# A change to a kernel

A Trainium2 kernel in Tile for eight cores. Each change is traced through the code before it is run; then its result is given, and at the end why.

## The inputs

From the reference program:

~~~python
D_MODEL = 1024
BATCH = 1
SEQ = 512
DEPTH = 2
N_MIXERS = 2
HEAD_DIM = 64
N_HEADS = D_MODEL // HEAD_DIM
FOX_HEADS = N_HEADS
DSA_Q_HEADS = N_HEADS
DSA_KV_HEADS = 4
GROUP = DSA_Q_HEADS // DSA_KV_HEADS
IDX_HEADS = 8
IDX_DIM = 64
TOPK_MAX = 256
Q_BLOCK = 128
D_FF = 2816
CONV_WIDTH = 3
EPS = 1e-6
FORGET_BIAS = 3.0
N_FOX_LAYERS = (DEPTH + 1) // 2
N_DSA_LAYERS = DEPTH // 2
FOX_IN = 3 * FOX_HEADS * HEAD_DIM + FOX_HEADS
DSA_QW = DSA_Q_HEADS * HEAD_DIM
DSA_KVW = DSA_KV_HEADS * HEAD_DIM
DSA_SPLITS = [DSA_QW, DSA_QW + DSA_KVW, DSA_QW + 2 * DSA_KVW,
              DSA_QW + 2 * DSA_KVW + IDX_HEADS * IDX_DIM,
              DSA_QW + 2 * DSA_KVW + IDX_HEADS * IDX_DIM + IDX_DIM]
DSA_IN = DSA_SPLITS[-1] + IDX_HEADS
kernel_name = 'hybrid_fox_dsa_convffn'
_drawn_inputs = setup_float32
def setup_float32(seed: int = 0) -> dict:
    key = jax.random.key(0)
    ks = jax.random.split(key, 24)
    f32 = jnp.float32
    def dense(k, shape, fan_in, mult=1.0):
        return jax.random.normal(k, shape, f32) * (mult * fan_in ** -0.5)
    def gain(k, shape):
        return 1.0 + 0.02 * jax.random.normal(k, shape, f32)
    return {
        'x': jax.random.normal(ks[0], (BATCH, SEQ, D_MODEL), f32),
        'c': jax.random.normal(ks[1], (BATCH, D_MODEL), f32),
        'w_ada': dense(ks[2], (DEPTH, D_MODEL, 6 * D_MODEL), D_MODEL, 0.5),
        'b_ada': 0.01 * jax.random.normal(ks[3], (DEPTH, 6 * D_MODEL), f32),
        'g_norm_mix': gain(ks[4], (DEPTH, D_MODEL)),
        'g_norm_ffn': gain(ks[5], (DEPTH, D_MODEL)),
        'fox_w_in': dense(ks[6], (N_FOX_LAYERS, D_MODEL, FOX_IN), D_MODEL),
        'fox_b_f': FORGET_BIAS + 0.1 * jax.random.normal(ks[7], (N_FOX_LAYERS, FOX_HEADS), f32),
        'fox_g_q': gain(ks[8], (N_FOX_LAYERS, HEAD_DIM)),
        'fox_g_k': gain(ks[9], (N_FOX_LAYERS, HEAD_DIM)),
        'fox_w_out': dense(ks[10], (N_FOX_LAYERS, FOX_HEADS * HEAD_DIM, D_MODEL), FOX_HEADS * HEAD_DIM),
        'dsa_w_in': dense(ks[11], (N_DSA_LAYERS, D_MODEL, DSA_IN), D_MODEL),
        'dsa_g_q': gain(ks[12], (N_DSA_LAYERS, HEAD_DIM)),
        'dsa_g_k': gain(ks[13], (N_DSA_LAYERS, HEAD_DIM)),
        'dsa_g_kidx': gain(ks[14], (N_DSA_LAYERS, IDX_DIM)),
        'dsa_w_out': dense(ks[15], (N_DSA_LAYERS, DSA_QW, D_MODEL), DSA_QW),
        'ffn_w_up': dense(ks[16], (DEPTH, D_MODEL, 2 * D_FF), D_MODEL),
        'ffn_conv_w': dense(ks[17], (DEPTH, CONV_WIDTH, D_FF), CONV_WIDTH),
        'ffn_conv_b': 0.01 * jax.random.normal(ks[18], (DEPTH, D_FF), f32),
        'ffn_w_down': dense(ks[19], (DEPTH, D_FF, D_MODEL), D_FF),
    }
def setup_float32(seed=0):
    import zlib
    import numpy as np
    out = dict(_drawn_inputs(seed))
    spreads = {}
    factors = {'g_norm_ffn': 3.821,
     'fox_b_f': 28.328,
     'fox_g_q': 7.79,
     'fox_g_k': 6.145,
     'dsa_g_q': 33.493,
     'dsa_g_k': 31.774,
     'dsa_g_kidx': 10.534,
     'ffn_conv_b': 5.371}
    for name, (base, spread) in spreads.items():
        noise = np.random.default_rng([zlib.crc32(name.encode()), seed]).standard_normal(out[name].shape)
        drawn = base * np.exp(spread * noise) if base else spread * noise
        out[name] = __import__('jax').numpy.asarray(drawn.astype(out[name].dtype))
    for name, factor in factors.items():
        out[name] = (out[name] * factor).astype(out[name].dtype)
    return out
def setup_inputs():
    return {k: jnp.asarray(v).astype(jnp.bfloat16) for k, v in setup_float32(0).items()}
~~~

## The kernel

This version passes the check below. Lines that stand in the diff are not repeated here, as marked.

~~~python
import numpy as np
import ml_dtypes
import concourse.bass as bass
from concourse import mybir
from concourse.kernels.custom_comms.mesh import tile_mesh_allgather_device, tile_mesh_alltoall_device
G = [list(range(8))]
ALL8 = ("core_a", "core_b", "hbm")
BF = mybir.dt.bfloat16
FH = mybir.dt.float16
F32 = mybir.dt.float32
ACT = mybir.ActivationFunctionType
ALU = mybir.AluOpType
AX = mybir.AxisListType
NEG = -1.0e30
def input_shard_spec():
    return {
        "c": (None, ALL8),
        "w_ada": (None, ALL8, None),
        "fox_b_f": (None, ALL8),
        "ffn_conv_w": (None, None, ALL8),
        "ffn_conv_b": (None, ALL8),
        "ffn_w_down": (None, ALL8, None),
    }
def _split3(v):
    v = np.asarray(v, np.float32)
    out = []
    for _ in range(3):
        p = v.astype(ml_dtypes.bfloat16)
        out.append(p)
        v = (v - p.astype(np.float32)).astype(np.float32)
    return out
def _constants():
    r = np.arange(128)
    ident = (r[:, None] == r[None, :]).astype(np.float32)
    blk = ((r[:, None] // 64) == (r[None, :] // 64)).astype(np.float32)
    stack2 = ((r[:, None] % 64) == np.arange(64)[None, :]).astype(np.float32)
    fh = np.concatenate([ident, np.ones((128, 128)), blk, stack2], 1).astype(np.float16)
    triu = (r[:, None] <= r[None, :]).astype(np.float32)
    causal = np.where(r[None, :] > r[:, None], NEG, 0.0)
    idst = ((r[:, None] % 64) == (r[None, :] % 64)).astype(np.float32)
    k = np.arange(512)
    khi, klo = (k // 2 * 2).astype(np.float32), (k % 2).astype(np.float32)
    krow = np.zeros((128, 512), np.float32)
    krow[0:3] = khi
    krow[3:6] = klo
    slopes = np.exp2(-8.0 * np.arange(1, 17, dtype=np.float32) / 16).astype(np.float32)
    arow = np.zeros((128, 8 * 128), np.float32)
    for j in range(2):
        for b in range(2):
            for pr in range(2):
                t = (j * 2 + b) * 2 + pr
                for i in range(2):
                    head = 8 * j + 4 * b + 2 * pr + i
                    for n, p in enumerate(_split3(slopes[head])):
                        cols = slice(t * 128 + i * 64, t * 128 + i * 64 + 64)
                        arow[n, cols] = float(p)
                        arow[3 + n, cols] = float(p)
    bf = np.concatenate([ident, np.ones((128, 128)), triu, causal, idst, krow, arow], 1).astype(ml_dtypes.bfloat16)
    sela = np.zeros((128, 128), np.float32)
    selb = np.zeros((128, 128), np.float32)
    for m in range(128):
        sela[m % 64, m] = 1
        selb[64 + m % 64, m] = 1
    f32 = np.concatenate([sela, selb], 1).astype(np.float32)
    kk = np.arange(512)[None, :]
    qq = np.arange(512)[:, None]
    cm = np.where(kk > qq, np.float32(NEG), (-kk * np.float32(1e-30)).astype(np.float32)).astype(np.float32)
    return fh, bf, f32, cm
def kernel(tc, ins, outs):
    nc = tc.nc
    out = outs[0]
# ... lines 72 to 78 stand in the diff
    from contextlib import ExitStack
    with ExitStack() as es:
        cp = es.enter_context(tc.sbuf_pool(name="cst", bufs=1))
        wk = es.enter_context(tc.sbuf_pool(name="wk", bufs=2))
        pa = es.enter_context(tc.psum_pool(name="pa", bufs=6))
        pb = es.enter_context(tc.psum_pool(name="pb", bufs=2))
        def T1(shape, dt, name, tag=None, bufs=None):
            if tag is None:
                return cp.tile(shape, dt, name=name)
            return cp.tile(shape, dt, name=name, tag=tag, bufs=bufs or 1)
        def EX(name, shape=(128, 8, 512), dt=FH):
            return T1(list(shape), dt, name, "ex", 2)
        def PA():
            return pa.tile([128, 512], F32, name="pa", tag="pa")
        def PB(dt=FH):
# ... lines 94 to 172 stand in the diff
        V.tensor_copy(gains[:], pg[:, 0:5])
        V.tensor_scalar(out=gains[:, 0:1], in0=gains[:, 0:1], scalar1=0.125, scalar2=None, op0=ALU.mult)
        V.tensor_scalar(out=gains[:, 2:3], in0=gains[:, 2:3], scalar1=0.125, scalar2=None, op0=ALU.mult)
# ... lines 176 to 223 stand in the diff
            p2 = PA()
            mm(p2[:], blkh, sq[:])
            rs = wk.tile([128, 512], F32, name="rs", tag="rs")
# ... lines 227 to 251 stand in the diff
        S.activation(out=le[:], in_=le[:], func=ACT.Exp, scale=-1.0)
# ... lines 253 to 258 stand in the diff
                V.tensor_copy(dst(n), r[:])
                if n < 2:
                    r2 = wk.tile([128, 4, 2], F32, name="spl", tag="spl")
                    V.tensor_tensor(out=r2[:], in0=r[:], in1=dst(n), op=ALU.subtract)
                    r = r2
        lfp = T1([128, 4, 3, 2], BF, "lfp")
        split3(lf, lambda n: lfp[:, :, n, :])
        ps = PA()
        for t in range(4):
            for t2 in range(t + 1):
                mm(ps[:, t * 6:t * 6 + 6], triu if t2 == t else oneb, lfp[:, t2, :, :].rearrange("p a b -> p (a b)"), t2 == 0, t2 == t)
        ncum = T1([128, 4, 2], F32, "ncum")
        V.tensor_reduce(out=ncum[:], in_=ps[:, 0:24].rearrange("p (t a b) -> p t b a", t=4, a=3), op=ALU.add, axis=AX.X, negate=True)
        cpt = T1([128, 4, 64], BF, "cpt")
        V.memset(cpt[:], 0.0)
        cv = cpt[:].rearrange("p t (h n) -> p t h n", h=2)
        split3(ncum, lambda n: cv[:, :, :, n])
        pk = PB(BF)
        for t in range(4):
            PE.transpose(pk[0:64, t * 128:(t + 1) * 128], cpt[:, t, :], idb)
        augk = T1([64, 512], BF, "augk")
        V.tensor_copy(augk[:], pk[0:64, 0:512])
        def softmax_tile(ps, n):
            nm = wk.tile([128, 1], F32, name="nm", tag="nm", bufs=4)
            V.tensor_reduce(out=nm[:], in_=ps, op=ALU.max, axis=AX.X, negate=True)
            p = wk.tile([128, 512], FH, name="pe", tag="pe", bufs=2)
            sm = wk.tile([128, 1], F32, name="sm", tag="sm", bufs=4)
            S.activation(out=p[:, 0:n], in_=ps, func=ACT.Exp, bias=nm[:], accum_out=sm[:])
            rc = wk.tile([128, 1], F32, name="rc", tag="rc", bufs=4)
            V.reciprocal(out=rc[:], in_=sm[:])
# ... lines 289 to 294 stand in the diff
        ptx = [ptx2[:, h, :, :] for h in range(2)]
        for t in range(4):
            n = (t + 1) * 128
            for h in range(2):
                hs = slice(64 * h, 64 * h + 64)
                ps = PA()
                mm(ps[:, 0:n], qn[hs, t * 128:n], kn[hs, 0:n], True, False)
                mm(ps[:, 0:n], oneb[32 * h:32 * h + 3, :], augk[32 * h:32 * h + 3, 0:n], False, False)
                mm(ps[:, t * 128:n], idb, caus, False, True)
                pn = softmax_tile(ps[:, 0:n], n)
                pt = PB()
                for kb in range(t + 1):
                    PE.transpose(pt[:, kb * 128:kb * 128 + 128], pn[:, kb * 128:kb * 128 + 128], idh)
                dst = ptx[h][:, 0:t + 1, t * 128:n]
                src = pt[:, 0:n].rearrange("p (k q) -> p k q", q=128)
                if h == 0:
                    V.tensor_copy(dst, src)
                else:
                    S.copy(out=dst, in_=src)
                for kb in range(t + 1):
                    mm(po[hs, t * 128:n], vf[:, kb, hs], ptx[h][:, kb, t * 128:n], kb == 0, kb == t)
# ... lines 316 to 340 stand in the diff
            return xnew
        ps = PA()
# ... lines 343 to 349 stand in the diff
            S.activation(out=sq[:], in_=xt[:], func=ACT.Square)
            ps = PA()
            for t in range(4):
                mm(ps[:, t:t + 1], sq[:, t * 128:(t + 1) * 128], oneb[:, 0:1])
            part = T1([128, 4], F32, "sp" + name)
            V.tensor_copy(part[:], ps[:, 0:4])
            allp = T1([128, 8, 4], F32, "sa" + name)
            tile_mesh_allgather_device(tc, allp[:], part[:], "R p f -> S p R f", replica_groups=G)
            ug = EX("ug" + name)
            tile_mesh_allgather_device(tc, ug[:], u[:], "R p f -> S p R f", replica_groups=G)
            ms = wk.tile([128, 4], F32, name="ms", tag="ms")
            V.tensor_reduce(out=ms[:], in_=allp[:].rearrange("p r n -> p n r"), op=ALU.add, axis=AX.X)
            ri = wk.tile([128, 4], F32, name="ri", tag="ri")
            rsqrt_small(ri[:], ms[:], 1.0 / 1024, epsc[:, 0:1])
            dg = wk.tile([128, 4, 128], FH, name="dg", tag="dg", bufs=1)
            ps = PA()
            for t in range(4):
                V.tensor_scalar(out=dg[:, t, :], in0=idh, scalar1=ri[:, t:t + 1], scalar2=None, op0=ALU.mult)
# ... lines 368 to 373 stand in the diff
                V.tensor_tensor(out=t_[:], in0=ug[:, c, :], in1=rbc[:], op=ALU.mult)
                if c % 2 == 0:
                    V.tensor_scalar(out=h[:, c, :], in0=t_[:], scalar1=mod[:, shcol + c:shcol + c + 1], scalar2=None, op0=ALU.add)
# ... lines 377 to 401 stand in the diff
                for j, (o, w) in enumerate(FM):
                    mm(ps[:], wdn[l][0:w, j, s * 128:(s + 1) * 128], at[0:w, j, :], j == 0, j == 2)
                if s % 2 == 0:
# ... lines 405 to 428 stand in the diff
        ho = [hod[:, c, 0, :] for c in range(8)]
        kin = T1([128, 512], FH, "kin")
        ps = PA()
        for c in range(8):
            mm(ps[:], wki[:, c, :], h[:, c, :], c == 0, c == 7)
        normheads(ps[:], kin[:], gains[:, 4:5])
        qiT = T1([128, 4, 64], FH, "qiT")
        ps = PA()
        for m in range(4):
            for c in range(8):
                mm(ps[:, m * 64:m * 64 + 64], wds[:, c, 1536 + m * 128:1536 + (m + 1) * 128], ho[c], c == 0, c == 7)
        S.copy(out=qiT[:].rearrange("p m q -> p (m q)"), in_=ps[:, 0:256])
        ps = PA()
        for c in range(8):
            mm(ps[:, 0:8], hod[:, c, :, :].rearrange("p b q -> p (b q)"), wds[:, c, 2112:2120], c == 0, c == 7)
        w2 = T1([128, 4], F32, "w2")
        wsc = float(8 ** -0.5 * 64 ** -0.5)
        pw = ps[:, 0:8].rearrange("p (a b) -> p a b", b=2)
        for b in range(2):
            V.tensor_scalar(out=w2[64 * b:64 * b + 64, :], in0=pw[64 * b:64 * b + 64, :, b], scalar1=wsc, scalar2=None, op0=ALU.mult)
        wsel = T1([128, 4, 64], FH, "wsel")
        for m in range(4):
            V.tensor_scalar(out=wsel[:, m, :], in0=stk, scalar1=w2[:, m:m + 1], scalar2=None, op0=ALU.mult)
        psc = PA()
        rel = T1([128, 4, 512], FH, "rel", "w6")
        for m in range(4):
            ps = PA()
            for b in range(2):
                sl_ = slice(64 * b, 64 * b + 64)
                mm(ps[sl_, :], qiT[sl_, m, :], kin[sl_, :])
            if m % 2 == 0:
                S.activation(out=rel[:, m, :], in_=ps[:], func=ACT.Relu)
            else:
                V.tensor_scalar(out=rel[:, m, :], in0=ps[:], scalar1=0.0, scalar2=None, op0=ALU.max)
        for b in range(2):
            for m in range(4):
                mm(psc[64 * b:64 * b + 64, 0:256], wsel[:, m, :], rel[:, m, b * 256:(b + 1) * 256], m == 0, m == 3)
        sc0 = T1([128, 256], F32, "sc0")
        V.tensor_tensor(out=sc0[:], in0=psc[:, 0:256], in1=cmt[:], op=ALU.add)
        scw = T1([128, 256], F32, "scw")
        top = T1([128, 128], F32, "top")
        cur = sc0
        for r in range(16):
            V.max(out=top[:, r * 8:(r + 1) * 8], in_=cur[:])
            if r < 15:
                V.match_replace(out=scw[:], in_to_replace=top[:, r * 8:(r + 1) * 8], in_values=cur[:], imm_value=-3.0e38)
                cur = scw
        kn1 = T1([128, 2, 512], FH, "kn1")
        for j in range(2):
            ps = PA()
            for c in range(8):
                mm(ps[:], wds[:, c, 1024 + j * 128:1024 + (j + 1) * 128], h[:, c, :], c == 0, c == 7)
            normheads(ps[:], kn1[:, j, :], gains[:, 3:4])
        qn1 = T1([128, 8, 64], FH, "qn1")
        ps = PA()
        for j in range(2):
            for i in range(4):
                t = j * 4 + i
                for c in range(8):
                    for b in range(2):
                        hd = (8 * j + 4 * b + i) * 64
                        mm(ps[64 * b:64 * b + 64, t * 64:t * 64 + 64], wds[:, c, hd:hd + 64], ho[c], c == 0, c == 7)
        normheads(ps[:], qn1[:].rearrange("p t q -> p (t q)"), gains[:, 2:3])
        v1 = T1([128, 4, 256], FH, "v1")
        for t in range(4):
            ps = PA()
            for c in range(8):
                mm(ps[:, 0:256], h[:, c, t * 128:(t + 1) * 128], wds[:, c, 1280:1536], c == 0, c == 7)
            S.copy(out=v1[:, t, :], in_=ps[:, 0:256])
        ps = PA()
        mm(ps[:, 0:128], f32c[:, 0:128], top[:])
        mm(ps[:, 128:256], f32c[:, 128:256], top[:])
        ab = T1([128, 128], F32, "ab")
        V.tensor_copy(ab[:], ps[:, 0:128])
        mx = T1([128, 128], F32, "mx")
        V.tensor_tensor(out=mx[:], in0=ps[:, 128:256][:, ::-1], in1=ab[:], op=ALU.max)
        th = T1([128, 1], F32, "th")
        V.tensor_reduce(out=th[:], in_=mx[:], op=ALU.min, axis=AX.X)
        V.tensor_scalar(out=th[:], in0=th[:], scalar1=-1e29, scalar2=None, op0=ALU.max)
        mb = T1([128, 512], BF, "mb")
        T.memset(mb[:], 0.0)
        for b in range(2):
            hs = slice(64 * b, 64 * b + 64)
            V.tensor_scalar(out=mb[hs, b * 256:(b + 1) * 256], in0=sc0[hs, :], scalar1=th[hs, :], scalar2=NEG, op0=ALU.is_lt, op1=ALU.mult)
        po = PA()
        for j in range(2):
            for b in range(2):
                hs = slice(64 * b, 64 * b + 64)
                pT = wk.tile([128, 4, 256], FH, name="pT", tag="pT")
                for pr in range(2):
                    t = (j * 2 + b) * 2 + pr
                    ps = PA()
                    mm(ps[:], qn1[hs, j * 4 + 2 * pr:j * 4 + 2 * pr + 2, :].rearrange("p i q -> p (i q)"), kn1[hs, j, :], True, False)
                    mm(ps[:], arow[:, t * 128:(t + 1) * 128], krow, False, False)
                    mm(ps[:], idst, mb[:], False, True)
                    pn = softmax_tile(ps[:], 512)
                    pt = PB()
                    for kb in range(4):
                        PE.transpose(pt[:, kb * 128:kb * 128 + 128], pn[:, kb * 128:kb * 128 + 128], idh)
                    dst = pT[:, :, pr * 128:(pr + 1) * 128]
                    src = pt[:, 0:512].rearrange("p (k q) -> p k q", q=128)
                    if pr == 0:
                        V.tensor_copy(dst, src)
                    else:
                        S.copy(out=dst, in_=src)
                for kb in range(4):
                    mm(po[hs, j * 256:(j + 1) * 256], v1[:, kb, (2 * j + b) * 64:(2 * j + b + 1) * 64], pT[:, kb, :], kb == 0, kb == 3)
        oT1 = T1([128, 512], FH, "oT1")
        V.tensor_copy(oT1[:], po[:])
        og1 = EX("og1")
        tile_mesh_allgather_device(tc, og1[:], oT1[:], "R p f -> S p R f", replica_groups=G)
        ps = PA()
        ogv = og1[:].rearrange("p r (t q) -> p r t q", q=64)
# ... lines 542 to 548 stand in the diff
        for t in range(4):
            PE.transpose(pt[:, t * 128:(t + 1) * 128], xb[:, t * 128:(t + 1) * 128], idb)
        xq = T1([128, 4, 128], BF, "xq")
        V.tensor_copy(xq[:].rearrange("p t f -> p (t f)"), pt[:, 0:512])
        fin = EX("fin", (128, 4, 8, 128), BF)
        tile_mesh_allgather_device(tc, fin[:], xq[:], "R p t f -> S p t R f", replica_groups=G)
        nc.sync.dma_start(out=out[0].rearrange("(t p) f -> p t f", p=128), in_=fin[:].rearrange("p t r f -> p t (r f)"))
~~~

## The check

Each version is built for the chip and then run in the instruction-level simulator with its race detector on. The run must end, and the outputs must be finite and agree with the reference within bounds. A version can fail by a data race, a semaphore race, a deadlock, NaN or inf, wrong values, a read of memory that it has not written, or a refusal by the build. The simulator fills memory that was never written with NaN and refuses most reads of bytes that still belong to an earlier tile. Tile gives a tile its slot at its first write; tiles of one tag take their slots in the order in which the code first writes them, while other ready work may be reordered; a deadlock over slots is found when the kernel is built.

## Change 1, to the kernel above

~~~diff
--- before.py
+++ after.py
@@ -72,7 +72,8 @@
     V, S, T, PE = nc.vector, nc.scalar, nc.gpsimd, nc.tensor
     c_fh, c_bf, c_f32, c_cm = _constants()
     d_fh = nc.inline_tensor(c_fh, name="cst_fh")
-    d_bf = nc.inline_tensor(c_bf, name="cst_bf")
+    d_bf = nc.inline_tensor(np.ascontiguousarray(c_bf[:, 0:640]), name="cst_bf")
+    d_ka = nc.inline_tensor(np.ascontiguousarray(c_bf[:, 640:2176]), name="cst_ka")
     d_f32 = nc.inline_tensor(c_f32, name="cst_f32")
     d_cm = nc.inline_tensor(c_cm, name="cst_cm")
     FM = ((0, 128), (128, 128), (256, 96))
@@ -94,79 +95,157 @@
             return pb.tile([128, 1024], dt, name="pb", tag="pb")
         spid = nc.sync.partition_id()
         vpid = nc.vector.partition_id()
+        S.preload_act_table_set("silu_and_others")
         cc0 = T1([128, 1], BF, "cc0")
         S.dma_start(out=cc0[:], in_=ins["c"][:, :].rearrange("o p -> p o"))
         wada = T1([128, 2, 6144], BF, "wada", "w24")
         nc.sync.dma_start(out=wada[:, 0, 0:2048], in_=ins["w_ada"][0, :, 0:2048])
         xin = ins["x"][0]
         xn = EX("xn", (128, 4, 1024), BF)
-        xh = EX("xh", (128, 4, 1024), FH)
-        for t in range(4):
-            nc.sync.dma_start(out=xn[:, t, :], in_=xin[t * 128:(t + 1) * 128, :])
         fh = T1([128, 448], FH, "fh")
         S.dma_start(out=fh[:], in_=d_fh[:, :])
-        bf = T1([128, 640 + 512 + 1024], BF, "bf")
-        S.dma_start(out=bf[:], in_=d_bf[:, :])
         vr = T1([128, 128], BF, "vr")
         S.dma_start(out=vr[0:96, :], in_=ins["b_ada"][:, :].rearrange("l (g p) -> (l g) p", p=128))
         S.dma_start(out=vr[96:112, :], in_=ins["g_norm_mix"][:, :].rearrange("l (g p) -> (l g) p", p=128))
         S.dma_start(out=vr[112:128, :], in_=ins["g_norm_ffn"][:, :].rearrange("l (g p) -> (l g) p", p=128))
-        gr = T1([5, 128], BF, "gr")
+        for t in range(4):
+            nc.sync.dma_start(out=xn[:, t, :], in_=xin[t * 128:(t + 1) * 128, :])
+        bf = T1([128, 640], BF, "bf")
+        S.dma_start(out=bf[:], in_=d_bf[:, :])
+        wfox = T1([128, 8, 386], BF, "wfox", "w6")
+        fsrc = ins["fox_w_in"][0].rearrange("(c p) n -> p c n", p=128)
+        nc.sync.dma_start(out=wfox[:, :, 256:384], in_=fsrc[:, :, bass.ds(spid * 128 + 2048, 128)])
+        nc.sync.dma_start(out=wfox[:, :, 384:386], in_=fsrc[:, :, bass.ds(spid * 2 + 3072, 2)])
+        gr = T1([5, 2, 64], BF, "gr")
         for n, k in enumerate(["fox_g_q", "fox_g_k", "dsa_g_q", "dsa_g_k", "dsa_g_kidx"]):
-            S.dma_start(out=gr[n:n + 1, 0:64], in_=ins[k][:, :])
-            S.dma_start(out=gr[n:n + 1, 64:128], in_=ins[k][:, :])
+            S.dma_start(out=gr[n:n + 1, :, :], in_=ins[k][0:1, :].unsqueeze(1).to_broadcast([1, 2, 64]))
         bfv = T1([128, 2], BF, "bfv")
         S.dma_start(out=bfv[:], in_=ins["fox_b_f"][0:1, :].to_broadcast([128, 2]))
+        for n in range(2):
+            nc.sync.dma_start(out=wfox[:, :, n * 128:(n + 1) * 128], in_=fsrc[:, :, bass.ds(spid * 128 + n * 1024, 128)])
         cvr = T1([8, 352], BF, "cvr")
         S.dma_start(out=cvr[0:6, :], in_=ins["ffn_conv_w"][:, :, :].rearrange("l t f -> (l t) f"))
         S.dma_start(out=cvr[6:8, :], in_=ins["ffn_conv_b"][:, :])
-        wfox = T1([128, 8, 386], BF, "wfox", "w6")
-        fsrc = ins["fox_w_in"][0].rearrange("(c p) n -> p c n", p=128)
-        for n in range(3):
-            nc.sync.dma_start(out=wfox[:, :, n * 128:(n + 1) * 128], in_=fsrc[:, :, bass.ds(spid * 128 + n * 1024, 128)])
-        nc.sync.dma_start(out=wfox[:, :, 384:386], in_=fsrc[:, :, bass.ds(spid * 2 + 3072, 2)])
-        nc.sync.dma_start(out=wada[:, 0, 2048:6144], in_=ins["w_ada"][0, :, 2048:6144])
         xo = T1([128, 4, 128], BF, "xo")
-        nc.sync.dma_start(out=xo[:], in_=xin[:, bass.ds(spid * 128, 128)].rearrange("(t p) f -> p t f", p=128))
-        nc.sync.dma_start(out=wada[:, 1, :], in_=ins["w_ada"][1, :, :])
         wfo = T1([128, 8, 128], BF, "wfo", "wo")
-        nc.sync.dma_start(out=wfo[:], in_=ins["fox_w_out"][0].rearrange("(c p) n -> p c n", p=128)[:, :, bass.ds(spid * 128, 128)])
         wff = [T1([128, 8 * 704 + 3072], BF, "wff0")]
         wup, wdn = [], []
+        wds = T1([128, 8, 2120], BF, "wds")
+        ka = T1([128, 1536], BF, "ka")
+        f32c = T1([128, 256], F32, "f32c")
+        cmt = T1([128, 256], F32, "cmt")
+        def gate(*tiles):
+            for t in tiles:
+                V.memset(t, 0.0)
+        def load_rest_ada():
+            gate(wada[0:1, 0, 2048:2049], wada[0:1, 0, 4096:4097])
+            for n in range(2):
+                nc.sync.dma_start(out=wada[:, 0, 2048 + 2048 * n:4096 + 2048 * n], in_=ins["w_ada"][0, :, 2048 + 2048 * n:4096 + 2048 * n])
+            nc.sync.dma_start(out=wfo[:], in_=ins["fox_w_out"][0].rearrange("(c p) n -> p c n", p=128)[:, :, bass.ds(spid * 128, 128)])
+            nc.sync.dma_start(out=xo[:], in_=xin[:, bass.ds(spid * 128, 128)].rearrange("(t p) f -> p t f", p=128))
+            for n in range(3):
+                nc.sync.dma_start(out=wada[:, 1, 2048 * n:2048 + 2048 * n], in_=ins["w_ada"][1, :, 2048 * n:2048 + 2048 * n])
         def load_ffn(l):
             wup.append(wff[l][:, 0:5632].rearrange("p (c n) -> p c n", c=8))
             wdn.append(wff[l][:, 5632:8704].rearrange("p (j n) -> p j n", j=3))
+            gate(wup[l][0:1, 0, 0:1])
             src = ins["ffn_w_up"][l].rearrange("(c p) n -> p c n", p=128)
             nc.sync.dma_start(out=wup[l][:, :, 0:352], in_=src[:, :, bass.ds(spid * 352, 352)])
             nc.sync.dma_start(out=wup[l][:, :, 352:704], in_=src[:, :, bass.ds(spid * 352 + 2816, 352)])
             nc.sync.dma_start(out=wdn[l][:, 0:2, :], in_=ins["ffn_w_down"][l, 0:256, :].rearrange("(j p) n -> p j n", p=128))
             nc.sync.dma_start(out=wdn[l][0:96, 2, :], in_=ins["ffn_w_down"][l, 256:352, :])
-        load_ffn(0)
-        wds = T1([128, 8, 2120], BF, "wds")
-        dsrc = ins["dsa_w_in"][0].rearrange("(c p) n -> p c n", p=128)
-        nc.sync.dma_start(out=wds[:, 0:4, :], in_=dsrc[:, 0:4, :])
-        nc.sync.dma_start(out=wds[:, 4:8, :], in_=dsrc[:, 4:8, :])
-        f32c = T1([128, 256], F32, "f32c")
-        nc.sync.dma_start(out=f32c[:], in_=d_f32[:, :])
-        cmt = T1([128, 256], F32, "cmt")
-        for b in range(2):
-            nc.sync.dma_start(out=cmt[64 * b:64 * b + 64, :], in_=d_cm[bass.ds(spid * 64, 64), b * 256:(b + 1) * 256])
+        def load_dsa():
+            dsrc = ins["dsa_w_in"][0].rearrange("(c p) n -> p c n", p=128)
+            gate(wds[0:1, 0, 0:1])
+            for n in range(4):
+                nc.sync.dma_start(out=wds[:, 2 * n:2 * n + 2, :], in_=dsrc[:, 2 * n:2 * n + 2, :])
+            nc.sync.dma_start(out=ka[:], in_=d_ka[:, :])
+            nc.sync.dma_start(out=f32c[:], in_=d_f32[:, :])
+            for b in range(2):
+                nc.sync.dma_start(out=cmt[64 * b:64 * b + 64, :], in_=d_cm[bass.ds(spid * 64, 64), b * 256:(b + 1) * 256])
         idh, oneh, blkh, stk = fh[:, 0:128], fh[:, 128:256], fh[:, 256:384], fh[:, 384:448]
         idb, oneb, triu, caus, idst = (bf[:, n * 128:(n + 1) * 128] for n in range(5))
-        krow, arow = bf[:, 640:1152], bf[:, 1152:2176]
+        krow, arow = ka[:, 0:512], ka[:, 512:1536]
         def mm(o, l, r, start=True, stop=True):
             return PE.matmul(o, lhsT=l, rhs=r, start=start, stop=stop)
         cs = T1([128, 1], F32, "cs")
         S.activation(out=cs[:], in_=cc0[:], func=ACT.Silu)
+        S.preload_act_table_set("natural_log_exp_and_others")
         cc = T1([128, 2], FH, "cc")
         V.tensor_copy(cc[:, 0:1], cs[:])
         V.tensor_tensor(out=cc[:, 1:2], in0=cs[:], in1=cc[:, 0:1], op=ALU.subtract)
+        mod = T1([128, 96], F32, "mod")
+        def matvec_send(blocks, tag):
+            n = len(blocks)
+            ps = PA()
+            for i, g in enumerate(blocks):
+                mm(ps[:, 2 * i:2 * i + 2], wada[:, g // 48, (g % 48) * 128:(g % 48 + 1) * 128], cc[:])
+            part = T1([128, n], F32, "modp" + tag)
+            V.tensor_reduce(out=part[:], in_=ps[:, 0:2 * n].rearrange("p (n t) -> p n t", t=2), op=ALU.add, axis=AX.X)
+            allp = T1([128, 8, n], F32, "moda" + tag)
+            tile_mesh_allgather_device(tc, allp[:], part[:], "R p f -> S p R f", replica_groups=G, stream="m")
+            return blocks, allp, tag
+        def matvec_take(h):
+            blocks, allp, tag = h
+            n = len(blocks)
+            s = T1([128, n], F32, "mods" + tag)
+            V.tensor_reduce(out=s[:], in_=allp[:].rearrange("p r n -> p n r"), op=ALU.add, axis=AX.X)
+            V.tensor_tensor(out=mod[:, blocks[0]:blocks[0] + n], in0=s[:], in1=vec[:, blocks[0]:blocks[0] + n], op=ALU.add)
+        mva = matvec_send(list(range(0, 16)), "a")
         pv = PB(BF)
         PE.transpose(pv[:, 0:128], vr[:], idb)
         vec = T1([128, 128], F32, "vec")
         V.tensor_copy(vec[:], pv[:, 0:128])
+        def rsqrt_small(o, i, scale, eps):
+            S.activation(out=o, in_=i, func=ACT.Ln, scale=scale, bias=eps)
+            S.activation(out=o, in_=o, func=ACT.Exp, scale=-0.5)
+        epsc = T1([128, 2], F32, "epsc")
+        V.memset(epsc[:, 0:1], 1e-6)
+        V.memset(epsc[:, 1:2], 1.0)
+        ss = T1([128, 4], F32, "ss")
+        ri0 = T1([128, 4], F32, "ri0")
+        dg0 = T1([128, 4, 128], FH, "dg0")
+        for t in range(4):
+            junk = wk.tile([128, 1024], BF, name="junk", tag="junk", bufs=2)
+            if t % 2 == 0:
+                S.activation(out=junk[:], in_=xn[:, t, :], func=ACT.Square, accum_out=ss[:, t:t + 1])
+            else:
+                V.tensor_tensor_reduce(out=junk[:], in0=xn[:, t, :], in1=xn[:, t, :], scale=1.0, scalar=0.0, op0=ALU.mult, op1=ALU.add, accum_out=ss[:, t:t + 1])
+                rsqrt_small(ri0[:, t - 1:t + 1], ss[:, t - 1:t + 1], 1.0 / 1024, epsc[:, 0:1])
+                for u in (t - 1, t):
+                    V.tensor_scalar(out=dg0[:, u, :], in0=idh, scalar1=ri0[:, u:u + 1], scalar2=None, op0=ALU.mult)
+        matvec_take(mva)
+        a0 = T1([128, 8], F32, "a0")
+        V.scalar_tensor_tensor(out=a0[:], in0=mod[:, 8:16], scalar=1.0, in1=vec[:, 96:104], op0=ALU.add, op1=ALU.mult)
+        load_rest_ada()
+        load_ffn(0)
+        hT = T1([128, 8, 512], FH, "hT", "hh", 2)
+        qn = T1([128, 512], FH, "qn")
+        kn = T1([128, 512], FH, "kn")
+        pq, pk_ = PA(), PA()
+        pvv = [PA(), PA()]
+        def fox_proj(c):
+            mm(pq[:], wfox[:, c, 0:128], hT[:, c, :], c == 0, c == 7)
+            mm(pk_[:], wfox[:, c, 128:256], hT[:, c, :], c == 0, c == 7)
+        for c in range(8):
+            pt = PA()
+            for t in range(4):
+                mm(pt[:, t * 128:t * 128 + 128], xn[:, t, c * 128:(c + 1) * 128], dg0[:, t, :])
+            if c % 2 == 0:
+                S.activation(out=hT[:, c, :], in_=pt[:], func=ACT.Identity, scale=a0[:, c:c + 1], bias=mod[:, c:c + 1])
+            else:
+                V.tensor_scalar(out=hT[:, c, :], in0=pt[:], scalar1=a0[:, c:c + 1], scalar2=mod[:, c:c + 1], op0=ALU.mult, op1=ALU.add)
+            if c >= 2:
+                fox_proj(c - 2)
+        fox_proj(6)
+        fox_proj(7)
+        for t2 in range(2):
+            for u in range(2):
+                t = 2 * t2 + u
+                for c in range(8):
+                    mm(pvv[t2][:, u * 130:u * 130 + 130], hT[:, c, t * 128:(t + 1) * 128], wfox[:, c, 256:386], c == 0, c == 7)
         pg = PB(BF)
-        PE.transpose(pg[:, 0:5], gr[:], idb[0:5, 0:5])
+        PE.transpose(pg[:, 0:5], gr[:].rearrange("p a b -> p (a b)"), idb[0:5, 0:5])
         for n, (o, w) in enumerate(FM):
             PE.transpose(pg[0:w, 8 + n * 8:16 + n * 8], cvr[:, o:o + w], idb[0:8, 0:8])
         gains = T1([128, 5], F32, "gains")
@@ -176,48 +255,6 @@
         cvt = T1([128, 3, 8], F32, "cvt")
         for n, (o, w) in enumerate(FM):
             V.tensor_copy(cvt[0:w, n, :], pg[0:w, 8 + n * 8:16 + n * 8])
-        mod = T1([128, 96], F32, "mod")
-        def matvec(blocks, tag):
-            n = len(blocks)
-            ps = PA()
-            for i, g in enumerate(blocks):
-                mm(ps[:, 2 * i:2 * i + 2], wada[:, g // 48, (g % 48) * 128:(g % 48 + 1) * 128], cc[:])
-            part = T1([128, n], F32, "modp" + tag)
-            V.tensor_reduce(out=part[:], in_=ps[:, 0:2 * n].rearrange("p (n t) -> p n t", t=2), op=ALU.add, axis=AX.X)
-            allp = T1([128, 8, n], F32, "moda" + tag)
-            tile_mesh_allgather_device(tc, allp[:], part[:], "R p f -> S p R f", replica_groups=G)
-            s = T1([128, n], F32, "mods" + tag)
-            V.tensor_reduce(out=s[:], in_=allp[:].rearrange("p r n -> p n r"), op=ALU.add, axis=AX.X)
-            V.tensor_tensor(out=mod[:, blocks[0]:blocks[0] + n], in0=s[:], in1=vec[:, blocks[0]:blocks[0] + n], op=ALU.add)
-        matvec(list(range(0, 16)), "a")
-        def rsqrt_small(o, i, scale, eps):
-            S.activation(out=o, in_=i, func=ACT.Ln, scale=scale, bias=eps)
-            S.activation(out=o, in_=o, func=ACT.Exp, scale=-0.5)
-        epsc = T1([128, 2], F32, "epsc")
-        V.memset(epsc[:, 0:1], 1e-6)
-        V.memset(epsc[:, 1:2], 1.0)
-        ss = T1([128, 4], F32, "ss")
-        for t in range(4):
-            junk = wk.tile([128, 1024], BF, name="junk", tag="junk", bufs=1)
-            if t % 2 == 0:
-                S.activation(out=junk[:], in_=xn[:, t, :], func=ACT.Square, accum_out=ss[:, t:t + 1])
-            else:
-                V.tensor_tensor_reduce(out=junk[:], in0=xn[:, t, :], in1=xn[:, t, :], scale=1.0, scalar=0.0, op0=ALU.mult, op1=ALU.add, accum_out=ss[:, t:t + 1])
-        ri0 = T1([128, 4], F32, "ri0")
-        rsqrt_small(ri0[:], ss[:], 1.0 / 1024, epsc[:, 0:1])
-        for t in range(4):
-            V.tensor_scalar(out=xh[:, t, :], in0=xn[:, t, :], scalar1=ri0[:, t:t + 1], scalar2=None, op0=ALU.mult)
-        a0 = T1([128, 8], F32, "a0")
-        V.scalar_tensor_tensor(out=a0[:], in0=mod[:, 8:16], scalar=1.0, in1=vec[:, 96:104], op0=ALU.add, op1=ALU.mult)
-        hT = T1([128, 8, 512], FH, "hT", "hh", 2)
-        for c2 in range(4):
-            pt = PB()
-            for u in range(2):
-                for t in range(4):
-                    PE.transpose(pt[:, u * 512 + t * 128:u * 512 + t * 128 + 128], xh[:, t, (2 * c2 + u) * 128:(2 * c2 + u + 1) * 128], idh)
-            c = 2 * c2
-            S.activation(out=hT[:, c, :], in_=pt[:, 0:512], func=ACT.Identity, scale=a0[:, c:c + 1], bias=mod[:, c:c + 1])
-            V.tensor_scalar(out=hT[:, c + 1, :], in0=pt[:, 512:1024], scalar1=a0[:, c + 1:c + 2], scalar2=mod[:, c + 1:c + 2], op0=ALU.mult, op1=ALU.add)
         def normheads(ps, o, g):
             sq = wk.tile([128, 512], FH, name="sq", tag="sq")
             S.activation(out=sq[:], in_=ps, func=ACT.Square, scale=0.25)
@@ -227,25 +264,12 @@
             S.activation(out=rs[:], in_=p2[:], func=ACT.Ln, scale=0.25, bias=epsc[:, 0:1])
             S.activation(out=rs[:], in_=rs[:], func=ACT.Exp, scale=-0.5)
             V.scalar_tensor_tensor(out=o, in0=ps, scalar=g, in1=rs[:], op0=ALU.mult, op1=ALU.mult)
-        qn = T1([128, 512], FH, "qn")
-        kn = T1([128, 512], FH, "kn")
-        for n, o in enumerate((qn, kn)):
-            ps = PA()
-            for c in range(8):
-                mm(ps[:], wfox[:, c, n * 128:(n + 1) * 128], hT[:, c, :], c == 0, c == 7)
-            normheads(ps[:], o[:], gains[:, n:n + 1])
         vf = T1([128, 4, 128], FH, "vf")
         fl = T1([128, 4, 2], F32, "fl")
         for t2 in range(2):
-            ps = PA()
+            pv2 = pvv[t2][:, 0:260].rearrange("p (u n) -> p u n", u=2)
             for u in range(2):
-                t = 2 * t2 + u
-                for c in range(8):
-                    mm(ps[:, u * 130:u * 130 + 130], hT[:, c, t * 128:(t + 1) * 128], wfox[:, c, 256:386], c == 0, c == 7)
-            pv2 = ps[:, 0:260].rearrange("p (u n) -> p u n", u=2)
-            S.copy(out=vf[:, 2 * t2:2 * t2 + 2, :], in_=pv2[:, :, 0:128])
-            for u in range(2):
-                V.tensor_tensor(out=fl[:, 2 * t2 + u, :], in0=ps[:, u * 130 + 128:u * 130 + 130], in1=bfv[:], op=ALU.add)
+                V.tensor_tensor(out=fl[:, 2 * t2 + u, :], in0=pv2[:, u, 128:130], in1=bfv[:], op=ALU.add)
         lf = T1([128, 4, 2], F32, "lf")
         le = T1([128, 4, 2], F32, "le")
         S.activation(out=le[:], in_=fl[:], func=ACT.Abs)
@@ -253,6 +277,11 @@
         S.activation(out=le[:], in_=le[:], func=ACT.Ln, bias=epsc[:, 1:2])
         V.tensor_scalar(out=lf[:], in0=fl[:], scalar1=0.0, scalar2=None, op0=ALU.min)
         V.tensor_tensor(out=lf[:], in0=lf[:], in1=le[:], op=ALU.subtract)
+        for t2 in range(2):
+            pv2 = pvv[t2][:, 0:260].rearrange("p (u n) -> p u n", u=2)
+            S.copy(out=vf[:, 2 * t2:2 * t2 + 2, :], in_=pv2[:, :, 0:128])
+        normheads(pq[:], qn[:], gains[:, 0:1])
+        normheads(pk_[:], kn[:], gains[:, 1:2])
         def split3(src, dst):
             r = src
             for n in range(3):
@@ -289,6 +318,7 @@
             pn = wk.tile([128, 512], FH, name="pn", tag="pn", bufs=2)
             V.tensor_scalar(out=pn[:, 0:n], in0=p[:, 0:n], scalar1=rc[:], scalar2=None, op0=ALU.mult)
             return pn
+        mvb = matvec_send(list(range(16, 48)), "b")
         oT = T1([128, 512], FH, "oT")
         po = PA()
         ptx2 = T1([128, 2, 4, 512], FH, "ptx", "yp")
@@ -316,25 +346,28 @@
         V.tensor_copy(oT[:], po[:])
         og = EX("og")
         tile_mesh_allgather_device(tc, og[:], oT[:], "R p f -> S p R f", replica_groups=G)
-        matvec(list(range(16, 96)), "b")
+        mvc = matvec_send(list(range(48, 96)), "c")
+        matvec_take(mvb)
         own = T1([128, 2, 6], F32, "own")
-        V.tensor_copy(own[:].rearrange("p l j -> p (l j)"), mod[:].rearrange("p (g r) -> p g r", r=8)[:, :, bass.ds(vpid, 1)].rearrange("p g r -> p (g r)"))
         gown = T1([128, 4], F32, "gown")
+        aown = T1([128, 4], F32, "aown")
         V.tensor_copy(gown[:], vec[:, 96:128].rearrange("p (g r) -> p g r", r=8)[:, :, bass.ds(vpid, 1)].rearrange("p g r -> p (g r)"))
-        aown = T1([128, 4], F32, "aown")
-        for l in range(2):
+        def own_mods(l):
+            V.tensor_copy(own[:, l, :], mod[:, l * 48:l * 48 + 48].rearrange("p (g r) -> p g r", r=8)[:, :, bass.ds(vpid, 1)].rearrange("p g r -> p (g r)"))
             V.scalar_tensor_tensor(out=aown[:, l:l + 1], in0=own[:, l, 1:2], scalar=1.0, in1=gown[:, l:l + 1], op0=ALU.add, op1=ALU.mult)
             V.scalar_tensor_tensor(out=aown[:, 2 + l:3 + l], in0=own[:, l, 4:5], scalar=1.0, in1=gown[:, 2 + l:3 + l], op0=ALU.add, op1=ALU.mult)
+        own_mods(0)
         xT = T1([128, 512], F32, "xT0")
         pt = PB(BF)
         for t in range(4):
             PE.transpose(pt[:, t * 128:(t + 1) * 128], xo[:, t, :], idb)
         V.tensor_copy(xT[:], pt[:, 0:512])
         cdiag = T1([128, 2, 3, 3, 128], BF, "cdiag")
-        for l in range(2):
+        def conv_diag(l):
             for j, (o, w) in enumerate(FM):
                 for tp in range(3):
-                    T.tensor_scalar(out=cdiag[0:w, l, j, tp, 0:w], in0=idb[0:w, 0:w], scalar1=cvt[0:w, j, l * 3 + tp:l * 3 + tp + 1], scalar2=None, op0=ALU.mult)
+                    V.tensor_scalar(out=cdiag[0:w, l, j, tp, 0:w], in0=idb[0:w, 0:w], scalar1=cvt[0:w, j, l * 3 + tp:l * 3 + tp + 1], scalar2=None, op0=ALU.mult)
+        conv_diag(0)
         def resid(ps, xt, gt, name):
             xnew = T1([128, 512], F32, name, "xT", 3)
             V.scalar_tensor_tensor(out=xnew[:], in0=ps, scalar=gt, in1=xt[:], op0=ALU.mult, op1=ALU.add)
@@ -343,7 +376,7 @@
         for c in range(8):
             mm(ps[:], wfo[:, c, :], og[:, c, :], c == 0, c == 7)
         xT = resid(ps[:], xT, own[:, 0, 2:3], "xT1")
-        def norm_gather(xt, a_col, shcol, name):
+        def norm_gather(xt, a_col, shcol, name, after):
             u = T1([128, 512], FH, "u" + name)
             V.tensor_scalar(out=u[:], in0=xt[:], scalar1=a_col, scalar2=None, op0=ALU.mult)
             sq = wk.tile([128, 512], BF, name="sqb", tag="sqb", bufs=1)
@@ -368,6 +401,7 @@
                 mm(ps[:, t * 128:(t + 1) * 128], oneh, dg[:, t, :])
             rbc = wk.tile([128, 512], FH, name="rbc", tag="rbc")
             V.tensor_copy(rbc[:], ps[:])
+            after()
             h = T1([128, 8, 512], FH, "h" + name, "hh", 2)
             for c in range(8):
                 t_ = wk.tile([128, 512], FH, name="hx", tag="hx", bufs=2)
@@ -377,25 +411,33 @@
                 else:
                     S.activation(out=h[:, c, :], in_=t_[:], func=ACT.Identity, bias=mod[:, shcol + c:shcol + c + 1])
             return h
-        def ffn(l, xt):
-            h = norm_gather(xt, aown[:, 2 + l:3 + l], l * 48 + 24, f"f{l}")
-            pu = [PA() for _ in range(6)]
+        def ffn(l, xt, after):
+            h = norm_gather(xt, aown[:, 2 + l:3 + l], l * 48 + 24, f"f{l}", after)
+            S.preload_act_table_set("silu_and_others")
+            at = T1([128, 3, 512], FH, f"at{l}", "at")
+            pu = [PA() for _ in range(3)]
             for c in range(8):
-                for n in range(6):
-                    o, w = FM[n % 3]
-                    o += 352 * (n // 3)
+                for n, (o, w) in enumerate(FM):
                     mm(pu[n][0:w, :], wup[l][:, c, o:o + w], h[:, c, :], c == 0, c == 7)
-            at = T1([128, 3, 512], FH, f"at{l}", "at")
+            asbs = []
             for j, (o, w) in enumerate(FM):
                 asb = T1([128, 514], FH, f"asb{l}{j}", f"asb{j}")
                 V.memset(asb[:, 0:2], 0.0)
-                S.copy(out=asb[0:w, 2:514], in_=pu[j][0:w, :])
+                if j == 1:
+                    V.tensor_copy(asb[0:w, 2:514], pu[j][0:w, :])
+                else:
+                    S.copy(out=asb[0:w, 2:514], in_=pu[j][0:w, :])
+                asbs.append(asb)
+            for j, (o, w) in enumerate(FM):
+                pgt = PA()
+                for c in range(8):
+                    mm(pgt[0:w, :], wup[l][:, c, 352 + o:352 + o + w], h[:, c, :], c == 0, c == 7)
                 pc = PA()
                 for tp in range(3):
-                    mm(pc[0:w, :], cdiag[0:w, l, j, tp, 0:w], asb[0:w, tp:tp + 512], tp == 0, tp == 2)
+                    mm(pc[0:w, :], cdiag[0:w, l, j, tp, 0:w], asbs[j][0:w, tp:tp + 512], tp == 0, tp == 2)
                 sl = wk.tile([128, 512], FH, name="sl", tag="sl")
                 S.activation(out=sl[0:w, :], in_=pc[0:w, :], func=ACT.Silu, bias=cvt[0:w, j, 6 + l:7 + l])
-                V.tensor_tensor(out=at[0:w, j, :], in0=pu[3 + j][0:w, :], in1=sl[0:w, :], op=ALU.mult)
+                V.tensor_tensor(out=at[0:w, j, :], in0=pgt[0:w, :], in1=sl[0:w, :], op=ALU.mult)
             yp = T1([128, 8, 512], FH, f"yp{l}", "yp")
             for s in range(8):
                 ps = PA()
@@ -405,24 +447,32 @@
                     V.tensor_copy(yp[:, s, :], ps[:])
                 else:
                     S.copy(out=yp[:, s, :], in_=ps[:])
+            S.preload_act_table_set("natural_log_exp_and_others")
             yr = EX(f"yr{l}")
             tile_mesh_alltoall_device(tc, yr[:], yp[:], replica_groups=G)
             ps = PA()
             for r in range(8):
                 mm(ps[:], idh, yr[:, r, :], r == 0, r == 7)
             return resid(ps[:], xt, own[:, l, 5:6], f"xf{l}")
-        xT = ffn(0, xT)
+        def after_f0():
+            load_dsa()
+        xT = ffn(0, xT, after_f0)
+        matvec_take(mvc)
+        own_mods(1)
         wdo = T1([128, 8, 128], BF, "wdo", "wo")
         osrc = ins["dsa_w_out"][0].rearrange("(j b i d) n -> b d j i n", j=2, b=2, i=4, d=64)
-        for b in range(2):
-            for j in range(2):
-                nc.sync.dma_start(out=wdo[64 * b:64 * b + 64, 4 * j:4 * j + 4, :], in_=osrc[b, :, j, :, bass.ds(spid * 128, 128)])
         wff.append(T1([128, 8 * 704 + 3072], BF, "wff1", "w24"))
-        load_ffn(1)
+        def after_d():
+            gate(wdo[0:1, 0, 0:1])
+            for b in range(2):
+                for j in range(2):
+                    nc.sync.dma_start(out=wdo[64 * b:64 * b + 64, 4 * j:4 * j + 4, :], in_=osrc[b, :, j, :, bass.ds(spid * 128, 128)])
+            load_ffn(1)
         wki = T1([128, 8, 128], BF, "wki")
         for b in range(2):
-            T.tensor_copy(wki[:, :, 64 * b:64 * b + 64], wds[:, :, 2048:2112])
-        h = norm_gather(xT, aown[:, 1:2], 48, "d")
+            S.copy(out=wki[:, :, 64 * b:64 * b + 64], in_=wds[:, :, 2048:2112])
+        conv_diag(1)
+        h = norm_gather(xT, aown[:, 1:2], 48, "d", after_d)
         hod = T1([128, 8, 2, 64], FH, "hod")
         for b in range(2):
             V.tensor_copy(hod[:, :, b, :], h[:, :, bass.ds(vpid * 64, 64)])
@@ -542,7 +592,7 @@
         for t in range(8):
             mm(ps[:], wdo[:, t, :], ogv[:, :, t, :], t == 0, t == 7)
         xT = resid(ps[:], xT, own[:, 1, 2:3], "xT2")
-        xT = ffn(1, xT)
+        xT = ffn(1, xT, lambda: None)
         xb = T1([128, 512], BF, "xb")
         V.tensor_copy(xb[:], xT[:])
         pt = PB(BF)
~~~

### Trace

1. The diff, in order.
 - `d_bf` is cut to columns 0:640 and `d_ka` takes 640:2176.
 - Loads are reordered. `xh` goes, `gr` becomes [5,2,64], and `ka` is a new tile. `gate` memsets precede `load_rest_ada`, `load_ffn` and `load_dsa`. ACT table preloads are added.
 - `matvec` splits into send and take on `stream="m"`, with blocks 0–15, 16–47 and 48–95.
 - The transposes of `xh` become matmuls of `xn` against `dg0`. `fox_proj` is interleaved, and `pq`, `pk_`, `pvv` are held in tag `pa`.
 - The `vf` copies and `normheads` move below the `lf` lines.
 - `own_mods(l)` and `conv_diag(l)` are per layer, and `conv_diag` moves to VectorE.
 - `norm_gather` gets `after`. `ffn` uses 3 `pu` banks, then `pgt` and `pc` per j.
 - `wdo` and `load_ffn(1)` move into `after_d`; `wki` is copied on ScalarE.

2. Constants. The `bf` concatenation is 5·128 = 640, then `krow` 512 and `arow` 1024, total 2176. `ka` is [128,1536], `krow = ka[:, 0:512]`, `arow = ka[:, 512:1536]`, so t = 7 reads 896:1024 of `arow`, its end. `ka` is filled in `load_dsa`, called from `after_f0` inside `ffn(0, ...)`, long before the layer-1 scores. All 128 rows are written. No index shifts.

3. Is every byte of `gr` written? Row n receives [1,64] unsqueezed to [1,1,64] and broadcast to [1,2,64]. The transpose input is `gr[:].rearrange("p a b -> p (a b)")`, [5,128]: each gain twice, as before. A DMA source may repeat, by the Trainium skill's DMA page. Closed.

4. Gates. `gate(wada[0:1, 0, 2048:2049], wada[0:1, 0, 4096:4097])` writes one element in each later chunk; DMAs n = 0, 1 cover 2048:4096 and 4096:6144 and overwrite them. Does the zero survive into `matvec_send(..., "b")`? The memset is traced before the DMA on overlapping bytes, so Tile orders that write pair, and the matmuls follow the DMA. The mva matmuls read columns 0:2048, disjoint from 2048. `wds[0:1,0,0:1]`, `wup[l][0:1,0,0:1]` and `wdo[0:1,0,0:1]` are likewise covered by their first DMA. The remaining DMAs are ungated, which changes only how early they start.

5. Shared slots. Tag `w24`: `wada`, then `wff1`, first written by the gate in `load_ffn(1)` from `after_d`. The last `wada` read is mvc's matmul, g = 95, traced before `ffn(0)`; its bank drains into `part` with no dependence on `wff1`. Tag `wo`: `wfo` is last read in the fox output projection, `wdo` is first written in `after_d`. Tag `ex`, two slots: `xn`, `og`, `ugf0`, `yr0`, `ugd`, and so on; `xn` ends with the `dg0` matmuls, before `og`. No reader of an old tile waits on a new one.

6. PSUM banks, tag `pa`, 6 slots. First writes run: mva's `ps`, pt0, pt1, pt2, `pq`, `pk_`, pt3, ... pt7, `pvv[0]`, `pvv[1]`. Trip c = 0 takes pt0. At c = 2, `fox_proj(0)` takes `pq` and `pk_`, leaving four slots for pt, each freed by its evacuation to `hT`. At c = 7, pt7 is evacuated, then `fox_proj(6)` and `fox_proj(7)` run. `pvv` makes four held banks. `normheads` then takes `p2` as a fifth. Could `pt` wait on `pq`? Evacuating `pt` needs `a0` and `mod`, which come from mva and `vec`, so no loop forms.

7. Accumulation. `pq` and `pk_` own whole banks, start at c = 0 and stop at c = 7, with no other start there. In `pvv[t2]`, u = 0 runs c 0–7 to its end before u = 1 starts; first_mm then clears bits but not data, by the Trainium skill's PSUM page, so columns 0:130 stay. In `pt` four single matmuls write disjoint 128-column blocks; nothing accumulates afterward.

8. Arithmetic of the new transposition: `lhsT` = `xn[:, t, c*128:(c+1)*128]`, rhs = `dg0[:, t, :]` = identity·ri. Output [feature, token] = xn[token, feature]·ri[token], the old `xh` transposed. bf16 against fp16 is also the pair in `wfox` with `hT`. For t = 1, `rsqrt_small` covers `ss[:, 0:2]`, and u = 0, 1 fill `dg0`; t = 3 covers 2:4. `epsc` is set above. All four `dg0` blocks are written.

9. `mod` under the new schedule. Take a writes 0:16 after `vec` exists; `a0` reads 8:16 and biases read 0:8. Take b writes 16:48; `own_mods(0)` reads 0:48 as 6 groups of 8 and `norm_gather` f0 reads 24:32. Take c writes 48:96 before `own_mods(1)` and before `"d"`, which reads 48:56. `aown[:, 0]` and `aown[:, 2]` come from l = 0, and 1 and 3 from l = 1, each before use; `gown` precedes both. Every column has a writer in time.

10. FFN banks. `pu` takes three banks and each is copied into its own `asb{j}`. The second loop takes `pgt` and `pc` per j, six at most, freed by Silu and the multiply; the multiply waits on `sl` and `pgt` only. `wup[l][:, c, 352+o:352+o+w]` matches the old 352·(n//3) offset, last end 704. The conv reads `asbs[j][0:w, tp:tp+512]`, columns 0:514, with 0:2 zeroed. The product has one PSUM input, as the VectorE rule asks.

11. Engines. `conv_diag` on VectorE and `wki` on ScalarE touch SBUF only. `wki` reads `wds` after `after_f0` traced its load. Is `conv_diag(1)` in time for `ffn(1)`? Yes, it precedes `"d"`. The pvv reads by ScalarE and VectorE share a bank; Tile serializes such same-bank pairs of two engines within one tile.

12. Space. Growth is about 2 KiB (`junk` to two buffers) plus 1 KiB (`dg0`); `ka` plus `bf` equal the old 4352 bytes. Large tiles: 24576 + 16384 + 17408 + 33920 + 16384 + 8192 and small ones, well below 208 KiB.

13. Collectives. Sends a, b and c use `stream="m"`, each with its own `allp` and `part`, issued in the same code order on all cores. Sends b and og can be in flight together on different streams; the helper's body is not printed, and no printed line gives two of them one buffer. The results do not depend on the `preload_act_table_set` names if activations load their own set, as the Trainium skill says is normally done.

14. Weighing. No step found a fault. The riskiest new access is the `pa` ring with four long-held banks; six slots and evacuation by `hT` close it. What is left is the unprinted stream handling. The forecast is a pass.

Verdict before the run: it passes the check (chance of passing: 80 in 100).

### Result

The version was refused by the build.

~~~text
ValueError: Not enough space for pool "wk" with 26.5625 kb per partition, max_allocated=0 in MemoryType.SB. There was 23.9375 kb per partition left
Pool allocated at kernel.py:92
~~~

## Trying a fix

The build refuses pool `wk`: it asks for 26.5625 kb per partition where 23.9375 kb are left, so 2.625 kb are missing. Two lines of the change use up the old margin. `junk`, [128, 1024] BF, is 2 KiB and goes from one buffer to two, inside `wk`. `dg0`, [128, 4, 128] FH, adds 1 KiB outside it, among the `T1` tiles. `bf` plus `ka` and the split `mod` tiles add nothing. The old demand was thus 24.5625 of about 24.9375. A repair must free at least 2.625 kb. One `junk` buffer less gives only 2. Tag `pT` already holds two 2 KiB slots in `wk`, used only in the layer-1 attention, long after the last `junk`. Sharing that tag drops 4 KiB and keeps both buffers and `dg0`.

~~~diff
--- before.py
+++ after.py
@@ -207,5 +207,5 @@
         dg0 = T1([128, 4, 128], FH, "dg0")
         for t in range(4):
-            junk = wk.tile([128, 1024], BF, name="junk", tag="junk", bufs=2)
+            junk = wk.tile([128, 1024], BF, name="junk", tag="pT", bufs=2)
             if t % 2 == 0:
                 S.activation(out=junk[:], in_=xn[:, t, :], func=ACT.Square, accum_out=ss[:, t:t + 1])
~~~

The demand of `wk` falls to 22.5625 kb, which leaves 1.375 kb of the 23.9375. All four `junk` tiles are first written before any `pT` and nobody reads them, so the slots are free when the attention starts and no wait can close a loop. Both shapes take 2048 bytes. What remains is a second fault that the refusal hid: the unprinted handling of `stream="m"`, the table preloads, or the `pa` ring. Chance of passing: 80 in 100.

The patched version passed the check.

The run confirms that the space shortage was the whole refusal and that the `pT` slots can carry `junk`; the later faults named in the forecast did not show. The patched version was not run on a chip. The patch cures the fault for the check: the two `junk` buffers no longer have slots of their own in `wk`. It gives up no line of the change, and no other printed place needs mending.

## Why change 1 failed

Every tag of a pool takes its buffer count times its largest tile on each partition, and all SBUF pools share one budget, so `wk` gets what the `T1` tiles leave. The message shows the shared budget, and the printed tags of `wk`, counted by this rule with 32-byte padding, add up to exactly its 26.5625 kb. Before the change only about 384 bytes of slack protected these lines. The removed `xh` sat in tag `ex`, whose two slots other tiles still need, and so freed nothing.

On a chip. The build refuses this version, so no program exists and nothing reaches a chip.

The trace in hindsight. Step 12 went wrong. Its growth, "about 2 KiB (`junk` to two buffers) plus 1 KiB (`dg0`)", is right, but "well below 208 KiB" was never added up. Its six large tiles come to 116864 bytes, and the "small ones" it waved through amount to about 70 KiB more in "cst": `cdiag` 4608, `w6` 6176, tag "xT" 6144, `asb` 3168, `at` 3072, `ka` 3072, `u` 3072 and many of 1 to 2 KiB.

Added with 32-byte padding, the printed `T1` tiles give about 188320 bytes. The SBUF page of the Trainium skill gives about 208 KiB usable, 212992 bytes. That leaves 24672, against 27200 for "wk", so the refusal could be seen beforehand; what the message says was left, 24512 bytes, differs by only 160. The patched version asks 23104 bytes for "wk".

The final step's riskiest access, the "pa" ring, was not what failed, and the patched version passes with that ring unchanged.

To carry over. When a change adds a tile under a new tag (an untagged tile counts as one), enlarges the largest tile of a tag or raises a tag's `bufs`, add up every tag of every SBUF pool in bytes against the roughly 208 KiB per partition. A removed tile whose tag still has other users, such as `xh` in "ex", frees nothing unless it was the largest of its tag or `bufs` is lowered with it.
